# A change to a kernel

A Trainium2 kernel in raw Bass. Each change is traced through the code before it is run; then its result is given, and at the end why.

## The inputs

From the reference program:

~~~python
D_MODEL = 2048
BATCH = 1
SEQ = 256
DEPTH = 4
GRID_W = 64
CTX_LEN = 256
N_MIXERS = 3
EPS = 1e-6
F_GROUPS = 4
M_HEADS = 8
M_DQK = D_MODEL // (2 * M_HEADS)
M_DV = D_MODEL // M_HEADS
M_QK = M_HEADS * M_DQK
M_V = M_HEADS * M_DV
M_CHUNK = 64
M_IN = 2 * M_QK + 3 * M_V + 4 * M_HEADS
A_HEADS = 16
A_KV = 4
A_HD = 128
A_GROUP = A_HEADS // A_KV
A_Q = A_HEADS * A_HD
A_KVW = A_KV * A_HD
A_IN = 2 * A_Q + 2 * A_KVW
A_BLOCK = 128
A_ROT_AXIS = A_HD // 2
ROPE_THETA = 10000.0
N_FNET = (DEPTH + 2) // 3
N_MLSTM = (DEPTH + 1) // 3
N_ATTN = DEPTH // 3
DEPTH_2 = 1
N_HEADS = 16
HEAD_DIM = 64
N_KV = 4
HEADS_PER_KV = N_HEADS // N_KV
ATTN_WIDTH = N_HEADS * HEAD_DIM
KV_WIDTH = N_KV * HEAD_DIM
N_NSA_BRANCHES = 3
CMP_BLOCK = 32
CMP_STRIDE = 16
CMP_HIDDEN = 4 * HEAD_DIM
SEL_BLOCK = 64
N_SEL = 16
N_FORCED_LOCAL = 2
WINDOW = 512
Q_CHUNK = 32
FORCE_BONUS = 1e4
NEG_INF = -1e30
ROPE_THETA_2 = 500000.0
ROPE_DIM = HEAD_DIM // 4
HEAD_OUT_WIDTH = D_MODEL // N_HEADS
def setup_inputs(seed=0):
    out = dict(first_inputs(seed))
    for name, value in second_inputs(seed + 1).items():
        if name != "x":
            out[name + "_2"] = value
    return out
def setup_inputs(seed=0):
    import zlib
    import numpy as np
    out = dict(_drawn_inputs(seed))
    spreads = {}
    factors = {'norm_g': 3.314,
     'mlstm_hn': 8.0,
     'attn_qn': 8.0,
     'attn_kn': 8.0,
     'q_norm_g_2': 8.0,
     'k_norm_cmp_g_2': 8.0,
     'k_norm_slc_g_2': 8.0,
     'k_norm_swa_g_2': 8.0,
     'cmp_pos_emb_k_2': 8.0,
     'cmp_pos_emb_v_2': 6.128,
     'b_router_group_2': 8.0,
     'b_router_expert_2': 5.835}
    for name, (base, spread) in spreads.items():
        noise = np.random.default_rng([zlib.crc32(name.encode()), seed]).standard_normal(out[name].shape)
        drawn = base * np.exp(spread * noise) if base else spread * noise
        out[name] = __import__('jax').numpy.asarray(drawn.astype(out[name].dtype))
    for name, factor in factors.items():
        out[name] = (out[name] * factor).astype(out[name].dtype)
    return out
~~~

## The kernel

This version passes the check below. Parts that the changes do not touch are left out, as marked.

~~~python
import itertools
import numpy as np
import concourse.bass as bass
from concourse import mybir
from contextlib import ExitStack
F32 = mybir.dt.float32
I32 = mybir.dt.int32
F32R = mybir.dt.float32r
BF16 = mybir.dt.bfloat16
ALU = mybir.AluOpType
ACT = mybir.ActivationFunctionType
AX = mybir.AxisListType.X
# ... lines 13 to 25 left out
GC = GP // 4
# ... lines 27 to 32 left out
    def up(self, sig, *names):
        sig.n += sig.step
        for name in names:
            self.now.setdefault(name, []).append((sig.sem, sig.n))
        return sig.sem, sig.step
    def at(self, *names):
        return [t for name in names for t in self.known[name]] if self.known else []
# ... lines 40 to 47 left out
    def wait_ge(self, *tokens):
        for group in tokens:
            for sem, value in group:
                if value > self.seen.get(id(sem), 0):
                    self.seen[id(sem)] = value
                    self.engine.wait_ge(sem, value)
# ... lines 54 to 61 left out
def _program(nc, I, out, stack):
# ... lines 63 to 83 left out
    ADAB = sb("ADAB", [128, 4, 48])
# ... lines 85 to 88 left out
    SML = sb("SML", [128, 640])
# ... lines 90 to 96 left out
    mm_done, hi_done, act_done = sig("mm_done"), sig("hi_done"), sig("act_done")
# ... lines 98 to 112 left out
    L = Ledger()
    place = {}
# ... lines 115 to 125 left out
        at = [0]
# ... lines 127 to 129 left out
            ap = AR[:, at[0] - size:at[0]]
            return ap.rearrange(shape, **kw) if shape else ap
        return carve
    cv = carver()
    F_Z = [*(cv(512) for _ in range(4)), *(AR[:, NAR - 1536 + 512 * i:NAR - 1024 + 512 * i] for i in range(2))]
    F_TMP = [cv(512) for _ in range(2)]
    F_SD = [cv(516, "p (c s n) -> p c s n", c=2, s=2) for _ in range(2)]
    F_Q = [cv(258, "p (s n) -> p s n", s=2) for _ in range(2)]
    F_CT = AR[:, 6668:7180].rearrange("p (c n) -> p c n", c=2)
    cv = carver()
    M_QK = [cv(1024, "p (a n) -> p a n", a=2) for _ in range(2)]
    M_V = cv(4 * 257, "p (t n) -> p t n", t=4)
    M_O = cv(1024, "p (t n) -> p t n", t=4)
    M_HH = cv(1024, "p (t n) -> p t n", t=4)
    M_P = [cv(1536) for _ in range(2)]
    M_E2 = cv(512)
    M_IG, M_LF = M_P[0][:, 0:512], M_P[0][:, 512:1024]
    M_C, M_ONE = M_CS[0:104, 0:512], M_CS[0:104, 512:552]
    M_CU, M_MX, M_E1 = M_P[0][:, 1024:1536], M_P[1][:, 0:512], M_P[1][:, 512:1024]
    M_ACOL = SML[:, 0:160].rearrange("p (t r) -> p t r", t=4)
    M_ECOL = SML[:, 160:320].rearrange("p (t r) -> p t r", t=4)
    M_GB, M_HN = SML[:, 320:321], SML[:, 321:337]
    M_ST = [SML[:, 340 + 16 * i:356 + 16 * i] for i in range(4)]
    M_PC = [0, 512, 1024, 1280]
    M_KEYS = {0: ([0], [0, 1]), 1: ([0, 1], [1]), 2: ([0, 1, 2], [0, 1, 2, 3]), 3: ([0, 1, 2, 3], [0, 1, 3])}
    cv = carver()
    A_VT = cv(2048, "p (t n) -> p t n", t=4)
    cv(2048)
    A_KH, A_KL = (ARR[:, at:at + 2048].rearrange("p (g n) -> p g n", g=4) for at in (2048, 8192))
    A_QH, A_QL = (ARR[:, at:at + 512].rearrange("p (h n) -> p h n", h=2) for at in (10240, 10752))
    A_PM = [cv(1024, "p (t n) -> p t n", t=2) for _ in range(2)]
    A_PT = [cv(1024, "p (s n) -> p s n", s=4) for _ in range(2)]
    A_RAW = A_PM[1].rearrange("p t n -> p (t n)")
    A_TAB = A_PM[0].rearrange("p t n -> p (t n)")
    A_COS, A_SIN = (A_RAW[:, 256 * i:256 * i + 256].rearrange("p (t n) -> p t n", t=2) for i in range(2))
    A_GAIN = [A_RAW[:, 512 + 128 * i:640 + 128 * i].rearrange("p (t n) -> p t n", t=1) for i in range(4)]
    A_CQ, A_SQ = (SML[:, 256 * i:256 * i + 256].rearrange("p (t n) -> p t n", t=2) for i in range(2))
    A_CK, A_SK = (A_TAB[:, 256 * i:256 * i + 256].rearrange("p (t n) -> p t n", t=2) for i in range(2))
    A_TK = A_TAB[:, 512:1024]
    A_KN = [A_PT[i // 2].rearrange("p s n -> p (s n)")[:, 512 * (i % 2):512 * (i % 2) + 512] for i in range(4)]
    A_Z = [[YT[:, 2 * i + tb, 0:256] for tb in range(2)] for i in range(2)]
    A_QR = [[YT[:, 4 + 2 * i + tb, 0:256] for tb in range(2)] for i in range(2)]
    A_TQ = [YT[:, 8 + tb, 0:256] for tb in range(2)]
    A_Y = [YT[:, 10 + i, 0:256] for i in range(2)]
    A_QS = [SML[:, 512 + 4 * i:516 + 4 * i] for i in range(2)]
    A_ST = [[SML[:, 520 + 8 * i + 4 * tb:524 + 8 * i + 4 * tb] for tb in range(2)] for i in range(2)]
    A_KS = SML[:, 536:552]
    A_JUNK = [SQR[i // 4][:, 128 * (i % 4):128 * (i % 4) + 128] for i in range(8)]
# ... lines 178 to 199 left out
    N_KC, N_VC = SML[:, 0:60], SML[:, 60:316].rearrange("p (g d) -> p g d", g=4)
    N_KN, N_PSC = SML[:, 316:320], SML[:, 320:336]
    N_GT = SML[:, 336:432].rearrange("p (t n) -> p t n", t=2)
    N_ST = [SML[:, 432 + 16 * i:448 + 16 * i] for i in range(8)]
# ... lines 204 to 212 left out
    N_SS = [SML[:, 496 + 16 * u:512 + 16 * u] for u in range(3)]
    N_GR = SML[:, 60:252]
# ... lines 215 to 224 left out
    GN = SML[:, 592:640]
    GE, GG = SML[:, 560:576], SML[:, 576:592]
# ... lines 227 to 231 left out
    E_RT, E_R, E_R2 = SML[:, 8:10], SML[:, 10:12], SML[:, 12:14]
    E_LA, E_LB = (M_CS[:, a:a + 12].rearrange("p (t n k) -> p t n k", t=2, n=3) for a in (288, 300))
    E_ORD = SML[:, 96:112].bitcast(I32)
    E_LT = SML[:, 128:168].rearrange("p (t n) -> p t n", t=2)
    E_C = SML[:, 168:521]
    E_RB, E_IDX4, E_IDX16, E_J, E_E32 = E_C[:, 0:20], E_C[:, 20:24], E_C[:, 24:40], E_C[:, 40:56], E_C[:, 56:72]
    E_D480, E_T32, E_BEFORE, E_TOK = E_C[:, 72:88], E_C[:, 88:95], E_C[:, 95:351], E_C[:, 351:353]
    E_SL = SML[:, 521:545].rearrange("p (b n) -> p b n", b=8)
# ... lines 240 to 263 left out
    def tile_of(u, j):
        return landing(u, slice(j, j + 1)).rearrange("p j a n -> p (j a) n" if u == 2 else "p j n -> p (j n)")
# ... lines 266 to 277 left out
        at = 256 * (1 - half) + 32 * (j % 8)
# ... lines 279 to 319 left out
    c2 = SML[:, 0:32]
    S2Q = AR[:, 8204:8718]
    S2 = S2Q[:, 2:514].rearrange("p (k n) -> p k n", n=32)[:, :, 0:2]
    SEL = SML[:, 64:68]
# ... lines 324 to 329 left out
        at = sum(map(len, LATER.values()))
# ... lines 331 to 363 left out
    def tensor_program(e):
# ... lines 365 to 396 left out
        def three(ps, job, wh, wl, c, cols, last=15):
# ... lines 398 to 439 left out
        def first_piece(tag, c0, banks, weight, block, ready, last):
            for c in (c0, c0 + 1):
                for m, ps in enumerate(banks):
                    w.wait_ge(L.at(*ready(c, m)))
                    for part in (0, 1):
                        e.matmul(ps, *weight(part, c - c0, m, block(HH_, c, m)), start=c == 0 and part == 0, stop=False)
            for c in (c0, c0 + 1):
                w.wait_ge(L.at(("h", tag, c)))
                for m, ps in enumerate(banks):
                    i = e.matmul(ps, *weight(0, c - c0, m, block(HL_, c, m)), start=False, stop=c == last)
            return i
        def kproject(tag, jobs, sources, cols, ready="h", between=()):
# ... lines 452 to 454 left out
            def columns(q, s, ms):
# ... lines 456 to 458 left out
                for m in ms:
                    if q == 0:
                        banks.append(acc(jobs[m]))
                    n = slice(128 * m, 128 * m + 128)
# ... lines 463 to 468 left out
            if tag == 2:
                pieces = weights(("out4",), [sources[n] for n in range(8)])
                for q in range(2):
                    columns(q, pieces[q], (0, 1))
                for q, s in enumerate(pieces):
                    columns(q, s, (2, 3) if q < 2 else (0, 1, 2, 3))
# ... lines 475 to 477 left out
            for q, s in enumerate(weights(("first", tag), [sources[n] for n in range(8)])):
# ... lines 479 to 491 left out
                for m in range(0 if q else 4, 4):
                    n = slice(128 * m, 128 * m + 128)
# ... lines 494 to 500 left out
        def tproject(job, sources, tag, cols, bank_of=acc, between=()):
# ... lines 502 to 504 left out
            for q, piece in enumerate([p for src in sources for p in halves(src)]):
# ... lines 506 to 513 left out
                for tb, ps in () if early else zip(tbs, banks):
                    t = slice(128 * tb, 128 * tb + 128)
# ... lines 516 to 555 left out
        def half_sums(tag, part, b):
            ps = bank(b, ("stat", tag, part))
            blocks = [slice(256 * part + 128 * i, 256 * part + 128 * i + 128) for i in range(2)]
# ... lines 559 to 639 left out
        def across(j):
            lg = [place[("lg", tb)] if j else bank(4 + tb, ("lg", tb)) for tb in range(2)]
            w.wait_ge(L.at(("x", "nsa", j), "r_wg"))
            for tb in range(2):
                t = slice(256 + 128 * tb, 384 + 128 * tb)
# ... lines 645 to 648 left out
        def turn_x(j, tx):
            for tb in range(2):
                t = slice(256 + 128 * tb, 384 + 128 * tb)
# ... lines 652 to 685 left out
        def halved(ps, s, tag, g, tb, ks):
            wh, wl = (part_of(W, s).rearrange("p (k n) -> p k n", n=256) for W in (WH, WL))
            w.wait_ge(L.at(("lo", s)))
            t = slice(128 * tb, 128 * tb + 128)
# ... lines 690 to 696 left out
        def first_gates():
# ... lines 698 to 709 left out
            def chunk(c, then={}):
# ... lines 711 to 713 left out
                for k, ps in enumerate(gates):
                    b = slice(128 * k, 128 * k + 128)
# ... lines 716 to 844 left out
        def mlstm():
# ... lines 846 to 855 left out
            ps = acc(("gt",))
# ... lines 857 to 862 left out
            i.then_inc(*L.up(mm_done, ("full", ("gt",))))
            for h in range(8):
# ... lines 865 to 868 left out
                for d in range(2):
                    ps = bank(4 + d, ("cb", h, d))
                    row = 32 * d + h
                    w.wait_ge(L.at("m_c"))
                    e.matmul(ps[:], M_ONE[:, row:row + 1].to_broadcast([104, 128]), M_C, start=True,
                             stop=True).then_inc(*L.up(mm_done, ("full", ("cb", h, d))))
                for k in range(4):
                    c0 = 0 if k < 2 else 256
                    ps = bank(6 + k % 2, ("S", h, k))
                    w.wait_ge(L.at(("qe", h), ("ke", h)))
                    e.matmul(ps[:, 0:512 - c0], qk[:, 1, 128 * k:128 * k + 128], qk[:, 0, c0:512], start=True,
                             stop=True).then_inc(*L.up(mm_done, ("full", ("S", h, k)), ("qk_used", h)))
# ... lines 881 to 888 left out
                for tb in range(4):
                    for d in range(2):
                        ps = bank(4 + (2 * tb + d) % 4, ("pv", h, tb, d))
                        ks = M_KEYS[tb][d]
                        for m, k in enumerate(ks):
                            c = M_PC[k] + 128 * tb - (0 if k < 2 else 256)
                            w.wait_ge(L.at(("p", h, k, d), ("ve", h), ("one", "v")))
                            i = e.matmul(ps[:, 0:257], M_P[d][:, c:c + 128], M_V[:, k, :], start=m == 0,
                                         stop=m == len(ks) - 1)
                        i.then_inc(*L.up(mm_done, ("full", ("pv", h, tb, d)), ("p_used", h), ("v_used", h)))
# ... lines 899 to 909 left out
        def attn():
# ... lines 911 to 924 left out
            def scores(h):
                j = h // 2
                w.wait_ge(L.at(("aql", j), ("akl", h // 4)))
                for tb in range(2):
                    ps = wrk(("as", h, tb))
                    t, g = slice(128 * tb, 128 * tb + 128), h // 4
# ... lines 931 to 943 left out
            def values(h):
                g = slice(128 * (h // 4), 128 * (h // 4) + 128)
                ps = wrk(("ao", h))
                w.wait_ge(L.at(("pt", h), ("av", "e")))
                for tb in range(2):
                    t = slice(128 * tb, 128 * tb + 128)
# ... lines 950 to 983 left out
                def at():
                    turn_keys(g)
                    turn_keys(g + 1)
# ... lines 987 to 993 left out
        def nsa():
# ... lines 995 to 1080 left out
            fill = N_FILL()
            def go(n):
                for _ in range(n):
                    if fill:
                        kind, *x = fill.pop(0)
# ... lines 1086 to 1176 left out
        def moe():
# ... lines 1178 to 1196 left out
            def late(half):
                ps = bank(7, ("e_late", half))
                w.wait_ge(L.at("e_late"))
                for b in range(4 * half, 4 * half + 4):
                    s = slice(128 * b, 128 * b + 128)
# ... lines 1202 to 1329 left out
    def scalar_program(e):
# ... lines 1331 to 1359 left out
        def root(tag, n):
# ... lines 1361 to 1364 left out
            e.activation(RT[:, 0:n // 128], ps[:, 0:n // 128], ACT.Sqrt, bias=EPSC[:], scale=1.0 / 2048).then_inc(
                *L.up(act_done, ("root", tag), *([] if tag == 3 else [("free", ("stat", tag))])))
            if tag == 3:
                e.activation(RT[:, 2:4], ps[:, 2:4], ACT.Sqrt, bias=EPSS[:], scale=1.0 / 2048).then_inc(
                    *L.up(act_done, ("root", tag), ("free", ("stat", tag))))
        def half_root(tag, part):
            w.wait_ge(L.at(("full", ("stat", tag, part)), ("table", tag)))
            e.activation(RT[:, 2 * part:2 * part + 2], place[("stat", tag, part)][:, 0:2], ACT.Sqrt, bias=EPSC[:],
# ... lines 1373 to 1381 left out
        def shifted(tag, j, i, cols, free):
# ... lines 1383 to 1387 left out
            e.activation(HH_[:, j, a:b], mo, ACT.Identity, bias=sh, scale=1.0).then_inc(
                *L.up(act_done, ("hh", tag, m)))
            if on_pool(cols, j, v):
                w.wait_ge(L.last(act_done))
                e.activation(mo, mo, ACT.Identity, bias=sh, scale=1.0).then_inc(*L.up(act_done, ("mo2", tag, m)))
        def split_norm(tag, before):
            def high(j, part):
                shifted(tag, j, part, ALL, [("full", ("out", before, 15, part))])
            def last_square(part, ready):
                w.wait_ge(L.at(("sum", before, 13), ready))
                t = slice(256 * part, 256 * part + 256)
# ... lines 1399 to 1420 left out
        def first_norm():
# ... lines 1422 to 1427 left out
            for u in range(8):
# ... lines 1429 to 1434 left out
                for j in (2 * u, 2 * u + 1):
# ... lines 1436 to 1441 left out
                    for i, ((a, b), v) in enumerate(segments(ALL)):
                        w.wait_ge(L.at(("mo", 0, 2 * j + i), mod(0, 0, j)))
                        e.activation(HH_[:, j, a:b], MOR[(2 * j + i) % 4], ACT.Identity, bias=MOD[:, 0, j, v:v + 1],
# ... lines 1445 to 1473 left out
        def outproject(tag, sq, free):
            w.wait_ge(L.at(*free))
            lag = 1
            for n in range(NB + lag):
# ... lines 1478 to 1491 left out
                if tag == "nsa" and n == NB:
                    w.wait_ge(L.at(("full", ("stat", "nsa"))), L.last(act_done))
                    e.activation(E_RT, place[("stat", "nsa")][:, 0:2], ACT.Sqrt, bias=EPSC[:], scale=1.0 / 2048).then_inc(
# ... lines 1495 to 1526 left out
        e.activation(SML[:, 32:64], c2, ACT.Tanh, scale=0.5).then_inc(*L.up(act_done, "tc2"))
        w.wait_ge(L.at("const"))
        e.activation(SML[:, 68:69], EPSC[:], ACT.Sqrt, scale=1.0).then_inc(*L.up(act_done))
# ... lines 1530 to 1538 left out
        def fnet(tag, before, jj, cols, free):
# ... lines 1540 to 1588 left out
            if tag == 3:
                w.wait_ge(L.at("ge2"))
                e.activation(GE, GE, ACT.Sqrt, bias=EPSC[:], scale=1.0).then_inc(*L.up(act_done, "ge"))
# ... lines 1592 to 1595 left out
        def mlstm():
            split_norm(1, 0)
            along(("first", 1))
            r = slice(0, 40)
            ps = place[("m_g",)]
            w.wait_ge(L.at(("full", ("m_g",)), "mlstm"))
            e.activation(M_IG[r], ps[0:40, :], ACT.Identity, bias=M_GB[0:40], scale=1.0).then_inc(
                *L.up(act_done, "m_ig"))
            e.activation(M_LF[r], ps[64:104, :], ACT.Identity, bias=M_GB[64:104], scale=1.0).then_inc(
# ... lines 1605 to 1608 left out
            e.activation(M_E1[r], M_E1[r], ACT.Exp, scale=-1.0).then_inc(*L.up(act_done))
            w.wait_ge(L.last(act_done))
            e.activation(M_E1[r], M_E1[r], ACT.Ln, bias=ONE[r, 0:1], scale=1.0).then_inc(*L.up(act_done, "m_ln"))
# ... lines 1612 to 1624 left out
                    *L.up(act_done, ("ke", h), ("free", ("k", h))))
            def vo(h):
                along(("vo", h))
                w.wait_ge(L.at(("full", ("vo", h))))
                if h:
                    w.wait_ge(L.at(("o_used", h - 1)))
                for tb in range(4):
                    e.activation(M_O[:, tb, :], place[("vo", h, tb)][:, 256:512], ACT.Tanh, scale=0.5).then_inc(
                        *L.up(act_done, ("oe", h), ("oe", h, tb), ("free", ("vo", h, tb))))
            def z_(n):
                if n:
                    along(("z", n))
                if n == 15:
                    for m in range(4):
                        split_y(1, m, ALL, [("full", ("z", 15))])
                gate(("z", n), 512, M_E2, [("ysq", 7)] if n == 15 else [("gated", 1, n - 1)] if n % 2 else
                     [("ysq", n // 2 - 1)] if n else [])
            q_(0)
            k_(0)
            z_(0)
            cut_to(plan[("vo", 0)][0] + 6)
# ... lines 1646 to 1658 stand in the diff
                    elif k == 1 and h < 7:
                        z_(2 * h + 1)
                    elif k == 2 and h < 7:
                        q_(h + 1)
                    elif k == 3 and h < 7:
                        k_(h + 1)
                if h:
                    w.wait_ge(L.at(("hh_used", h - 1)))
                for tb in range(4):
                    w.wait_ge(L.at(("pvs", h, tb, 0)))
                    e.activation(M_HH[:, tb, :], place[("pv", h, tb, 0)][:, 0:256], ACT.Copy,
                                 scale=M_ST[2 * tb % 4][:, 0:1]).then_inc(
                        *L.up(act_done, ("pvx", h, tb), ("free", ("pv", h, tb, 0))))
                s = M_ST[h % 4]
                w.wait_ge(L.at(("yo", h), ("gated", 1, 2 * h + 1 if h < 7 else 14)))
                for tb in range(4):
                    if tb >= 2:
                        w.wait_ge(L.last(act_done))
                    e.activation(M_E2[:, 256 * (tb % 2):256 * (tb % 2) + 256], M_HH[:, tb, :], ACT.Square, scale=1.0,
                                 accum_out=s[:, 4 + tb:5 + tb]).then_inc(*L.up(act_done, ("ysq", h)))
                w.wait_ge(L.last(act_done))
                e.activation(s[:, 8:12], s[:, 4:8], ACT.Sqrt, bias=EPSC[:], scale=1.0 / 256).then_inc(
# ... lines 1681 to 1692 left out
        def attn():
# ... lines 1694 to 1709 left out
            e.activation(A_KS, A_KS, ACT.Sqrt, bias=EPSC[:], scale=1.0 / 128).then_inc(*L.up(act_done, "ks"))
# ... lines 1711 to 1735 left out
            def root_of(j):
                w.wait_ge(L.at(("qsum", j)))
                e.activation(A_QS[j % 2], A_QS[j % 2], ACT.Sqrt, bias=EPSQ[:], scale=1.0).then_inc(
# ... lines 1739 to 1745 left out
            def exponentials(h):
                if h >= 2:
                    w.wait_ge(L.at(("pm_used", h - 2)))
                for tb in range(2):
# ... lines 1750 to 1752 left out
                    e.activation(A_PM[h % 2][:, tb, :], place[("as", h, tb)][:], ACT.Exp, bias=s[:, 1:2],
                                 scale=A_QS[h // 2 % 2][:, n:n + 1], accum_out=s[:, 2:3]).then_inc(
                        *L.up(act_done, ("ax", h, tb), ("free", ("as", h, tb))))
            def turned(h):
# ... lines 1757 to 1759 left out
                e.activation(A_PT[h % 2][:, 2:4, :], place[("at", h, 1)].rearrange("p (s n) -> p s n", s=2), ACT.Copy,
                             scale=1.0).then_inc(*L.up(act_done, ("pt", h), ("free", ("at", h, 1))))
# ... lines 1762 to 1826 left out
        def nsa():
# ... lines 1828 to 1833 left out
            def rope_root(job, n=256):
                w.wait_ge(L.at(("full", ("r1", *job))))
                e.activation(N_RQ[:, 0:n], place[("r1", *job)][:, 0:n], ACT.Sqrt, bias=EPSC[:],
# ... lines 1837 to 1843 left out
            def roots(u):
                w.wait_ge(L.at(("ss", u, 0), ("ss", u, 1)))
                e.activation(N_SS[u], N_SS[u], ACT.Sqrt, bias=EPSC[:], scale=1.0 / 64).then_inc(
# ... lines 1847 to 1925 left out
            fill = N_FILL()
            def go(n):
                for _ in range(n):
                    if fill:
                        kind, *x = fill.pop(0)
# ... lines 1931 to 1938 left out
            e.activation(SML[0:15, 60:316], place[("vc2",)][0:15, 0:256], ACT.Copy, scale=0.5).then_inc(
                *L.up(act_done, "n_vc", ("free", ("vc2",))))
            for tb in range(2):
                go(2)
                w.wait_ge(L.at(("cmx", tb)))
                e.activation(N_CMP[:, tb, :], N_CMP[:, tb, :], ACT.Exp, scale=ISC).then_inc(
                    *L.up(act_done, ("cme", tb)))
            def exponentials(p):
                for i in range(2):
                    h = 2 * p + i
                    for tb in range(2):
# ... lines 1950 to 1953 left out
                        for br in range(2):
                            e.activation(P[:, br, :], P[:, br, :], ACT.Exp, bias=s[:, 2 + br:3 + br], scale=ISC,
# ... lines 1956 to 1981 left out
        def moe():
# ... lines 1983 to 1989 left out
            def first_exp():
                for tb in range(2):
                    w.wait_ge(L.at("e_log"))
                    e.activation(E_S[:, 80 + 4 * tb:84 + 4 * tb], E_LT[:, tb, 0:4], ACT.Exp, bias=E_S[:, 88 + tb:89 + tb],
                                 scale=1.0, accum_out=E_S[:, 90 + tb:91 + tb]).then_inc(*L.up(act_done, "e_exp"))
                e.activation(E_S[:, 92:94], E_S[:, 94:96], ACT.Exp, scale=1.0).then_inc(*L.up(act_done, "e_exp"))
# ... lines 1996 to 2059 left out
    def vector_program(e):
# ... lines 2061 to 2066 left out
        def tt(o, a, b, op, *names):
            e.tensor_tensor(o, a, b, op).then_inc(*done(*names))
        def ts(o, a, s1, s2, op0, op1, *names):
            e.tensor_scalar(o, a, s1, s2, op0, op1).then_inc(*done(*names))
# ... lines 2071 to 2074 left out
        def copy(o, a, *names):
            e.tensor_copy(o, a).then_inc(*done(*names))
# ... lines 2077 to 2092 left out
        def ada_block(l, b, sides=(0, 1)):
            for half in sides:
                a = ada[0]
                ada[0] += 1
                k = slice(1024 * half, 1024 * half + 1024)
# ... lines 2098 to 2115 left out
        def ada_finish(l, part, b0, b1):
            p = slice(16 * part + b0, 16 * part + b1)
# ... lines 2118 to 2147 left out
        def mod_of(c):
            l, g = divmod(c, N1)
            turned = place[("adt", c)][:, 0:GP].rearrange("p (b j) -> p b j", j=4)
            bias = lambda b: ADAB[:, l, b].rearrange("p (b a) -> p b a", a=1).to_broadcast([128, GC, 2])
            p, q = slice(GC * g, GC * g + GC), slice(16 + GC * g, 16 + GC * g + GC)
            w.wait_ge(L.at(("full", ("adt", c))))
            tt(MOD[:, l, q, :], turned[:, :, 2:4], bias(q), ALU.add)
            tt(MOD[:, l, p, :], turned[:, :, 0:2], bias(p), ALU.add, ("mod", l, 0, g), ("free", ("adt", c)))
# ... lines 2156 to 2174 left out
        def first_norm():
# ... lines 2176 to 2182 left out
            for u in range(8):
# ... lines 2184 to 2206 left out
                if u == 1:
                    w.wait_ge(L.at(("full", ("sc", 1, 2))))
                    copy(SCB[:, 1, 1024:1536], place[("sc", 1, 2)][:], ("scb", 1, 2), ("free", ("sc", 1, 2)))
# ... lines 2210 to 2256 left out
        def last_half(tag):
            job, t = ("out", tag, 15, 1), slice(256, 512)
# ... lines 2259 to 2263 left out
        def split_norm(tag, before):
            settle(tag, 1)
            late = []
            def scale(j, part):
                m, t = 2 * j + part, slice(256 * part, 256 * part + 256)
# ... lines 2269 to 2275 left out
            def low():
                j, part = late.pop(0)
                m, t = 2 * j + part, slice(256 * part, 256 * part + 256)
# ... lines 2279 to 2313 left out
        def square_sum(tag, n):
            w.wait_ge(L.at(("sq", tag, n)), L.last(dve_done))
            r, x = (RS, SQR[n % 2]) if tag in ("x0", 0, 1, 3) else (RA, SQR[n % 2][:, 0:256])
            if n == 0:
                copy(r, x, ("sum", tag, n))
# ... lines 2319 to 2323 left out
        def outproject(tag, cols):
# ... lines 2325 to 2327 left out
            for n in range(NB):
# ... lines 2329 to 2370 left out
                if tag == "nsa" and n == 12:
                    w.wait_ge(L.at("moe"))
                    copy(E_ONE, ONE[:])
                    copy(E_UPP, JUNK[:, 640:768], "moe_r")
# ... lines 2375 to 2392 left out
        stt(SML[:, 32:64], SML[:, 32:64], 1.0, c2, ALU.add, ALU.mult)
        w.wait_ge(L.last(dve_done), L.at("const"))
        scaled(S2, SML[:, 32:64].rearrange("p (k v) -> p k v", v=2), 0.5, ALU.mult, "s2")
        for n in range(NB - 1):
            square_sum("x0", n)
        for v, q in ((0, 0), (0, 2), (1, 0)):
            w.wait_ge(L.at(("full", ("sc", v, q))))
            copy(SCB[:, v, 512 * q:512 * q + 512], place[("sc", v, q)][:], ("scb", v, q), ("free", ("sc", v, q)))
# ... lines 2401 to 2489 left out
        def mlstm():
# ... lines 2491 to 2495 left out
            r = slice(0, 40)
# ... lines 2497 to 2500 left out
            copy(M_ONE[r], IDN[r, 0:40])
            copy(M_ONE[64:104], IDN[r, 0:40])
# ... lines 2503 to 2525 left out
            copy(M_C[r], M_E1[r])
# ... lines 2527 to 2533 left out
                    bg(2 if n else 0)
                else:
                    for m in range(4):
                        split_y(1, m, ALL)
                gate(("z", n), YT[:, n, :], M_E2, ("gated", 1, n))
                if n == 15:
                    for m in range(4, 9):
                        split_y(1, m, ALL)
            def vo(h):
                along(("vo", h))
                w.wait_ge(L.at(("full", ("vo", h))))
                if h:
                    w.wait_ge(L.at(("v_used", h - 1)))
                for tb in range(4):
                    w.wait_ge(L.at(("oe", h, tb)))
                    copy(M_V[:, tb, 0:256], place[("vo", h, tb)][:, 0:256], ("ve", h), ("free", ("vo", h, tb)))
            def along_vo(h, first):
                for q in range(first, 8):
                    cut_to(plan[("vo", h)][0] + q + NP)
                    bg(2 if q in (2, 5) and h else 1)
            z_(0)
# ... lines 2555 to 2572 stand in the diff
                        p = M_P[d][:, M_PC[k]:M_PC[k] + 512 - c0]
                        w.wait_ge(L.at(("pa", h, k, d), ("full", ("S", h, k))))
                        tt(p, p, place[("S", h, k)][:, 0:512 - c0], ALU.mult, ("p", h, k, d), ("free", ("S", h, k)))
                    if k == 0 and h:
                        z_(2 * h)
                    elif k == 1 and h < 7:
                        z_(2 * h + 1)
                    elif k == 2 and h < 7:
                        along(("q", h + 1))
                        bg(2)
                    elif k == 3 and h < 7:
                        along(("k", h + 1))
                for tb in range(4):
                    for d in range(2):
                        ps = place[("pv", h, tb, d)]
                        s = M_ST[(2 * tb + d) % 4][:, 0:1]
                        w.wait_ge(L.at(("full", ("pv", h, tb, d))))
                        stt(s, ps[:, 256:257], -1.0, M_ECOL[:, tb, 32 * d + h:32 * d + h + 1], ALU.mult, ALU.max)
                        w.wait_ge(L.last(dve_done))
                        tt(s, ps[:, 256:257], s, ALU.max)
                        w.wait_ge(L.last(dve_done))
                        recip(s, s, ("pvs", h, tb, d))
                        if d:
                            w.wait_ge(L.last(dve_done), L.at(("pvx", h, tb)))
                            stt(M_HH[:, tb, :], ps[:, 0:256], s, M_HH[:, tb, :], ALU.mult, ALU.add,
                                ("free", ("pv", h, tb, d)))
                w.wait_ge(L.last(dve_done), L.at(("oe2", h)))
# ... lines 2600 to 2619 left out
        def attn():
# ... lines 2621 to 2637 left out
            for q in range(8):
                cut_to(s0 + q + NP)
                if q == 0:
                    for tb in range(4):
                        copy(A_VT[:, tb, :], place[("av", tb)][:], ("av", "e"), ("free", ("av", tb)))
# ... lines 2643 to 2697 left out
            def turned(h):
# ... lines 2699 to 2705 left out
                copy(A_PT[h % 2][:, 0:2, :], place[("at", h, 0)].rearrange("p (s n) -> p s n", s=2), ("pt", h),
                     ("free", ("at", h, 0)))
            def values(h):
# ... lines 2709 to 2711 left out
                for tb in range(2):
                    t = slice(128 * tb, 128 * tb + 128)
# ... lines 2714 to 2805 left out
        def nsa():
# ... lines 2807 to 2812 left out
            def angles():
                w.wait_ge(L.at("pos", "nsa_c"))
                copy(N_PF, N_PI)
# ... lines 2816 to 2822 left out
                copy(N_KF, N_KI)
# ... lines 2824 to 2827 left out
                ts(N_RR, N_RR, PI_F, -PI_F, ALU.min, ALU.max, "rr")
            def tables():
                w.wait_ge(L.at("sin", "cos"))
                c, s = (x[:, 0:32].rearrange("p (t n) -> p t n", t=2) for x in (N_COS, N_SIN))
                copy(N_TC[:, 0, :, :], c)
                scaled(N_TC[:, 1, :, 0:8], s[:, :, 0:8], -1.0, ALU.mult)
                copy(N_TC[:, 1, :, 8:16], s[:, :, 8:16])
                for g in range(4):
                    copy(N_CC[0][:, g, :], N_COS[:, 32:47])
                    copy(N_CC[1][:, g, :], N_SIN[:, 32:47], "ccs")
            def by_64(ap):
                return ap.rearrange("p (h n) -> p h n", n=64)
            def sums(u, job):
                if u:
                    w.wait_ge(L.at(("qn_used", u - 1)))
                for tb in range(2):
# ... lines 2844 to 2849 left out
                    else:
                        for br in range(2):
                            gain = N_GR[:, 64 + 64 * br:128 + 64 * br].rearrange("p (a n) -> p a n", a=1)
                            b = slice(256 * br, 256 * br + 256)
# ... lines 2854 to 2873 left out
            def turned_heads(u):
                w.wait_ge(L.at(("full", ("nq", u, 1))))
                copy(N_QB[:, 4 * u + 2:4 * u + 4, :], place[("nq", u, 1)].rearrange("p (n t) -> p n t", n=2), ("qb", u),
                     ("free", ("nq", u, 1)))
            def strides(i):
                w.wait_ge(L.at("w2", ("xst", "fin"), ("t2", i)))
                for u in range(2):
                    for g in range(4):
                        copy(N_MV[i][:, 8 * u:8 * u + 8, 15 * g:15 * g + 15].rearrange("p r n -> p n r"),
                             N_KD[i][:, g, :].rearrange("p (m r) -> p m r", r=16)[:, u:u + 15, 0:16:2],
                             ("mv", i))
                copy(N_MV[i][:, :, 60:61], N_POS[:, i, :].rearrange("p (j a) -> p j a", a=1), ("mv", i))
# ... lines 2886 to 2898 left out
            for i, name in enumerate(("n_kc", "n_vc")):
                for b in range(2):
                    w.wait_ge(L.at(("full", (name, b))))
                    copy(N_KR[i][:, b, :], place[(name, b)][:, 0:256], ("kr", i), ("free", (name, b)))
            s0 = plan[("n_q", 0)][0]
            for q in range(8):
# ... lines 2905 to 2907 left out
                elif q == 3:
                    w.wait_ge(L.at("rabs"))
                    ts(N_KF, N_KF, -1.0, float(np.pi / 2), ALU.mult, ALU.add, "rcos")
# ... lines 2911 to 2952 left out
            for q in range(8):
# ... lines 2954 to 2961 left out
                elif q == 7:
                    hidden_out(1, 1)
                    w.wait_ge(L.at(("full", ("nk", 1)), ("t2", 1)))
                    copy(N_KR[1], place[("nk", 1)].rearrange("p (g t) -> p g t", g=2), ("kr", 3),
# ... lines 2966 to 2968 left out
            for tb in range(2):
                copy(N_VV[:, tb, :], place[("n_v", 2 + tb)][:], ("n_v", "e"), ("free", ("n_v", 2 + tb)))
# ... lines 2971 to 2973 left out
            ts(g48, g48, 0.5, 0.5, ALU.mult, ALU.add, "gsig")
# ... lines 2975 to 2983 left out
            def pool_in(n):
# ... lines 2985 to 2988 left out
                copy(u, ps[:, 256:512])
# ... lines 2990 to 2995 left out
            fill = N_FILL()
            def go(n):
                for _ in range(n):
                    if fill:
                        kind, *x = fill.pop(0)
# ... lines 3001 to 3011 left out
            copy(SML[:, 336:432], place[("gtr",)][:, 0:96], ("free", ("gtr",)))
# ... lines 3013 to 3036 left out
            def join(heads):
                pooled = sum(1 for kind, *x in N_FILL()[:len(N_FILL()) - len(fill)] if kind == "out")
# ... lines 3039 to 3077 left out
            def pair_out(p):
                w.wait_ge(L.at(("full", ("no", p)), *([("ot_used", p - 1)] if p else [])))
                copy(N_OT, place[("no", p)][:, 0:256], ("ot", p), ("free", ("no", p)))
# ... lines 3081 to 3086 left out
            for p in range(8):
                for i in range(2):
# ... lines 3089 to 3091 left out
                    copy(T[:, 2, :], B[:, 0:256], ("npt", h), ("free", ("nb", h)))
                    copy(T[0:15, 3, :], B[0:15, 256:512], ("npt", h), ("free", ("nb", h)))
# ... lines 3094 to 3122 left out
        def moe():
# ... lines 3124 to 3153 left out
            ts(off, group, 1e30, -1e30, ALU.mult, ALU.add)
# ... lines 3155 to 3205 left out
            copy(E_ORD, order_in, "ord")
# ... lines 3207 to 3214 left out
            for half, s in ((0, slot_of), (1, slot_on)):
                n = slice(512 * half, 512 * half + 512)
# ... lines 3217 to 3232 left out
            def late_1():
# ... lines 3234 to 3245 left out
                copy(mixed[:, :, 2], E_TOK)
# ... lines 3247 to 3250 left out
                copy(E_LA[:, :, :, 0], mixed)
                then()
                copy(E_LB[:, :, 1, 0], apart)
# ... lines 3254 to 3256 left out
            def scales(half):
                w.wait_ge(L.at(("full", ("e_late", half))))
                b = slice(4 * half, 4 * half + 4)
# ... lines 3260 to 3268 left out
            def copies(u, which):
                for j in which:
# ... lines 3271 to 3277 left out
                    copy(out, source, ("e_dyn", u, j), ("e_copied", u))
# ... lines 3279 to 3284 left out
            def hidden_in(half):
                w.wait_ge(L.at(("full", ("e_ht", half, 1))))
                copy(E_HT[:, 1, 512 * half:512 * half + 512], place[("e_ht", half, 1)][:], ("e_hs", half), ("free", ("e_ht", half, 1)))
# ... lines 3288 to 3296 left out
            def add_last(u):
# ... lines 3298 to 3301 left out
                else:
                    copy(E_SUM, place[("e_last", u)][:], *names)
# ... lines 3304 to 3343 left out
    def gpsimd_program(e):
# ... lines 3345 to 3357 left out
                        *done(("h", tag, j), ("hm", tag, m)))
        load("ident", (IDN[:], "ident"))
        e.memset(S2Q, 0.0).then_inc(*done("const"))
        e.memset(ONE[:], 1.0).then_inc(*done("const"))
        e.memset(EPSC[:], EPS).then_inc(*done("const"))
        e.memset(EPSS[:], EPS * EPS).then_inc(*done("const"))
        e.memset(EPSQ[:], 128 * EPS).then_inc(*done("const"))
        load("first", (ADAB[:], "ada_b"), (NG[:], "norm_g"), (SEL, "sel"))
        e.memset(MSK[:], 1.0).then_inc(*done())
        w.wait_ge(L.last(pool_done))
        e.memset(MSK[0:1, :], 0.0).then_inc(*done())
        w.wait_ge(L.last(pool_done))
        e.tensor_scalar(NMSK[:], MSK[:], -1.0, 0.0, ALU.mult, ALU.add).then_inc(*done("const"))
        w.wait_ge(L.at(("adap_used", 15)))
        load("gains", (GN, "gains"))
        load("ct0", (F_CT, "dft_t"))
        load("mlstm", (M_GB, "m_bg"), (M_HN, "m_hn"))
        def mlstm():
            modnorm(1, ALL)
            def vo(h):
                w.wait_ge(L.at(("oe", h)))
                e.tensor_scalar(M_O[:], M_O[:], 0.5, 0.5, ALU.mult, ALU.add).then_inc(*done(("oe2", h)))
            vo(0)
            for h in range(8):
                for k in range(4):
                    g0 = 128 * k - (0 if k < 2 else 256)
                    for d in range(2):
                        pd = M_P[d][:, M_PC[k] + g0:M_PC[k] + g0 + 128]
                        sg = 1 if d == 0 else -1
                        w.wait_ge(L.at(("pe", h, k, d)))
                        e.affine_select(out=pd, in_=pd, compare_op=ALU.is_ge, fill=0.0, base=0,
                                        pattern=[[sg, 128]], channel_multiplier=-sg).then_inc(
                            *done(("pa", h, k, d)))
                if h < 7:
                    vo(h + 1)
        def attn():
            w.wait_ge(L.at(("x", 1, 15)))
            load("attn", (A_RAW[:, 0:256], "cos1"), (A_RAW[:, 256:512], "sin1"), (A_RAW[:, 512:1024], "qkn"))
            modnorm(2, ALL)
        def gainnorm(tag, dst):
            for j in range(1, NB, 2):
                w.wait_ge(L.at(("hh", tag, j)))
                hi, lo = dst(j)
                e.tensor_tensor(lo, MOR[j % 4], hi, ALU.subtract).then_inc(*done(("h", tag, j), ("hm", tag, j)))
        def nsa():
            w.wait_ge(L.at(("full", ("out", 3, 15)), ("x", 3, 15)))
            load("masks", (MC[:, 3072:3552], "cm_add"), (MC[:, 3552:4032], "cm_mul"), (MC[:, 2048:3072], "cnt"),
                 (JUNK[:, 0:768], "masks"))
            load("pos", (N_PI, "positions"))
            load("nsa_c", (N_CST[:, 0:273], "nsa_c"), (N_KN, "nsa_kn"), (N_PSC, "pool_s"), (N_GR, "nsa_gr"))
            load("w2", (N_W2, "w2"), (N_POS, "pos"))
            gainnorm("nsa", lambda j: (HHF[:, j, 256:512], HL_[:, j, 256:512]))
            w.wait_ge(*(L.at(("h", "nsa", j)) for j in range(NB)))
            for i in range(2):
                w.wait_ge(L.at(("kr", i)))
                for par in range(2):
                    p = slice(64 * par, 64 * par + 64)
# ... lines 3415 to 3463 left out
    def sync_program(e):
        w = Once(e)
        at = [plan["split"][plan["first"][3]], 0]
        passed = set()
        def load_expert(u, i):
            w.wait_ge(L.at(*dead_before(u)))
            source = I["e_w"][8 * u + i]
            if u == 2:
                k = slice(4 * (i % 4), 4 * (i % 4) + 4)
                place, source = E_XS[:, i // 4, k, 256:512], source.rearrange("p (j n) -> p j n", n=256)
            else:
                place, source = landing(u, slice(2 * i, 2 * i + 2)), source.rearrange("p (j n) -> p j n", n=512)
# ... lines 3476 to 3507 left out
        for kind, *x in plan["sp"]:
# ... lines 3509 to 3518 left out
            elif kind == "rows":
                q = slice(512 * x[0], 512 * x[0] + 512)
# ... lines 3521 to 3660 left out
    full = np.zeros((128, 128))
# ... lines 3662 to 3670 left out
def layout(x, c, ctx, c_ctx, ada_w, ada_b, norm_g, fnet_w_gate, fnet_w_out, mlstm_w_in,
# ... lines 3672 to 3711 left out
    for at, src in ((0, 0), (64, 8), (32, 16), (96, 24)):
# ... lines 3713 to 3731 left out
    at = [0]
# ... lines 3733 to 3767 left out
    gu = np.concatenate([w_expert_gate_2[0], w_expert_up_2[0]], 2).reshape(8, 2, 16, 128, 512).transpose(2, 0, 3, 1, 4).copy()
# ... lines 3769 to 3784 left out
~~~

## The check

Each version is built for the chip and then run in the instruction-level simulator with its race detector on. The run must end, and the outputs must be finite and agree with the reference within bounds. A version can fail by a data race, a semaphore race, a deadlock, NaN or inf, wrong values, a read of memory that it has not written, or a refusal by the build. The simulator fills memory that was never written with NaN and refuses most reads of bytes that still belong to an earlier tile.

## Change 1, to the kernel above

~~~diff
--- before.py
+++ after.py
@@ -1646,13 +1646,17 @@
             w.wait_ge(L.at("m_c", "m_a"))
             e.activation(M_MX[r], M_MX[r], ACT.Exp, scale=-1.0).then_inc(*L.up(act_done, "m_e"))
             vo(0)
+            w.wait_ge(L.at("columns"))
             for h in range(8):
+                if h:
+                    w.wait_ge(L.at(("p_used", h - 1)))
                 for k in range(4):
-                    n = 512 if k < 2 else 256
+                    c0 = 0 if k < 2 else 256
                     for d in range(2):
-                        p = M_P[d][:, M_PC[k]:M_PC[k] + n]
-                        w.wait_ge(L.at(("pt", h, k, d)))
-                        e.activation(p, p, ACT.Exp, scale=1.0).then_inc(*L.up(act_done, ("pe", h, k, d)))
+                        w.wait_ge(L.at(("full", ("cb", h, d))))
+                        e.activation(M_P[d][:, M_PC[k]:M_PC[k] + 512 - c0], place[("cb", h, d)][:, c0:512], ACT.Exp,
+                                     bias=M_ACOL[:, k, 32 * d + h:32 * d + h + 1], scale=1.0).then_inc(
+                            *L.up(act_done, ("pe", h, k, d), *([("free", ("cb", h, d))] if k == 3 else [])))
                 for k in range(4):
                     if k == 0 and h:
                         z_(2 * h)
@@ -2555,18 +2559,9 @@
             along_vo(0, 3)
             vo(0)
             w.wait_ge(L.at(("full", ("gt",))))
-            copy(SML[:, 0:320], place[("gt",)][:, 0:320], ("free", ("gt",)))
+            copy(SML[:, 0:320], place[("gt",)][:, 0:320], "columns", ("free", ("gt",)))
             w.wait_ge(L.last(dve_done))
             for h in range(8):
-                w.wait_ge(L.at(*(("full", ("cb", h, d)) for d in range(2))))
-                if h:
-                    w.wait_ge(L.at(("p_used", h - 1)))
-                for k in range(4):
-                    c0 = 0 if k < 2 else 256
-                    for d in range(2):
-                        p = M_P[d][:, M_PC[k]:M_PC[k] + 512 - c0]
-                        ts(p, place[("cb", h, d)][:, c0:512], M_ACOL[:, k, 32 * d + h:32 * d + h + 1], 0.0,
-                           ALU.add, ALU.min, ("pt", h, k, d), *([("free", ("cb", h, d))] if k == 3 else []))
                 for k in range(4):
                     for d in range(2):
                         c0 = 0 if k < 2 else 256
~~~

### Trace

1. The diff, in order.
   - Scalar, before the head loop: adds a wait on "columns".
   - Scalar, per head: adds a wait on ("p_used", h-1). Exp now reads PSUM ("cb", h, d) (bank 4+d), takes a bias column from M_ACOL (SML), writes M_P[d], and raises ("pe", h, k, d). At k == 3 it also raises ("free", ("cb", h, d)).
   - Vector: the copy into SML[:, 0:320] also raises "columns".
   - Vector: the block that waited on cb and p_used, and wrote min(cb + a, 0) under ("pt", h, k, d), is gone.

2. Is M_ACOL written before its first read? `copy(SML[:, 0:320], place[("gt",)][:, 0:320], "columns", ...)` covers SML 0:160, which is M_ACOL. Scalar waits for "columns" before head 0. The copy is the only writer shown for that range, and it runs once. At h=7, d=1 the column is 39, inside 40. The read is covered for every head.

3. Are the shapes and operands legal? For k=0,1, c0=0, so 512 columns go to M_P offsets 0 and 512. For k=2,3, c0=256, so 256 columns go to offsets 1024 and 1280. The last ends at 1536, the size of the carve. The source `[:, c0:512]` has equal length. ScalarE may read PSUM, and a [128,1] per-partition bias is what ACTIVATE takes, according to the Trainium skill's ScalarE page. It computes func(scale*in + bias), so this is exp(cb + a).

4. M_P[0] and M_P[1] also held M_IG, M_LF, M_CU, M_MX and M_E1. Can Scalar's first Exp overwrite these while they are still read? "columns" is raised by a copy that waits for ("full", ("gt",)), which is raised after the turning matmuls. Vector's earlier reads come before that copy in its strict FIFO, on the same counted dve_done semaphore. M_C and M_ONE, which feed the cb matmuls, sit in M_CS. The removed Vector write stood behind the same copy, and Scalar now stands behind it explicitly.

5. Reuse of M_P between heads. At h=1 Scalar waits for ("p_used", 0), whose tokens are the pv matmuls of all tb and d, the last being tb=3, d=1. Those matmuls waited for ("p", 0, k, d), raised by Vector's product, which waited for ("pa", 0, k, d) from gpsimd. Head 0's readers and writers are therefore finished for each block the matmuls use. Are all k, d products covered? M_KEYS gives d=0 keys 0,1,2,3 over the tiles, and d=1 keys 0,1,2,3. All eight appear. The same holds at h=7 with p_used of 6.

6. What did the removed Vector waits also order? Vector's next writes to M_P wait for ("pa", h, k, d) and ("full", ("S", h, k)). "pa" follows gpsimd's wait on "pe", which follows Scalar's waits on cb and p_used. The later M_ST and M_HH writes wait for full pv of the same head. M_ECOL is covered by Vector's own wait after the copy. Nothing on the printed lines loses its order.

7. PSUM banks. cb in banks 4 and 5 has one reader now, Scalar. Its free token moves to the k=3 activation, after the k=0,1,2 reads in the same FIFO, one per d. The next tenants are pv tiles: (0,0) in bank 4 and (0,1) in bank 5. They are taken through `bank(...)`, whose body is left out but which serves every tenant. pv also waits for p, hence for pe at every k it uses. S in banks 6 and 7 keeps its Vector reader.

8. Could there be a cycle? Scalar at head h formerly waited for pt, which itself needed cb and p_used of h-1; now it waits for these directly, at the same program place. PE issues pv(h-1) before cb(h). The free tokens of pv(h-1) come from Scalar's pvx and Vector's stt, both in the previous head's body. At h=0, "columns" comes after Vector's vo(0), which needs oe from Scalar's vo(0), and that stands before the new wait. No cycle closes.

9. The minimum with 0 is gone. Do used entries depend on it? M_C and the columns look like a stabilised exponent, a key term minus a running maximum; the lines that form them are partly left out. Allowed key/query pairs would then have exponents of at most 0 apart from rounding, so the clamp changes them by a rounding step. The bound on wrong values is hardly touched.

10. Masked pairs can have positive exponents, since the maximum does not include them. In the diagonal 128 columns, gpsimd's `affine_select` with fill=0.0 replaces them before Vector's product. It selects, so an inf there becomes 0 and no inf*0 arises.

11. Masked blocks off the diagonal are not selected: k=1, d=0, queries 0:128, and k=0, d=1, queries 128:256, among others. They can hold large values, multiplied by S by Vector. Do they reach a matmul? For tb=0, d=0 the keys are [0]; for tb=1, d=1 they are [1]; tb=2, d=0 uses [0,1,2]; tb=3, d=1 uses [0,1,3]. k=3, tb=2, d=0 and k=2, tb=3, d=1 are skipped. Each such block is exactly the one never read, so even an inf stays dead.

12. Can it be inf at all? The distance reaches 255 tokens, and fp32 exp overflows near 88, so a mean forget decay above about 0.35 per token would do it. The gate bias and weights are in left-out lines. The stated check demands finite outputs, which step 11 protects; an objection to a dead intermediate is the open risk.

13. Weighing. Synchronisation, banks, shapes and bias ownership close. The riskiest new access is Scalar's write into M_P over the old gate rows and the previous head, closed by `w.wait_ge(L.at("columns"))` and the p_used wait. The residual risk is an overflowed exponential in discarded blocks. The forecast is a pass, with inf on the way as the alternative.

Verdict before the run: it passes the check (chance of passing: 66 in 100).

### Result

The version produced NaN or inf.

~~~text
NonfiniteError: dt.float32@PS5_set:[[512, 128], [1, 512]]_acted has 430 nonfinite elements, 0.6561279296875%
~~~

## Trying a fix

Step 12 names it. PS5_set is bank 5, the ("cb", h, 1) tile; 512 columns mean k=0 or 1; "_acted" is the unclamped Exp, infinite in 430 elements. This repair clamps before Exp, still on Scalar, diagonals included, hence Relu of the negated sum.

~~~diff
--- before.py
+++ after.py
@@ -1655,7 +1655,10 @@
                     for d in range(2):
                         w.wait_ge(L.at(("full", ("cb", h, d))))
-                        e.activation(M_P[d][:, M_PC[k]:M_PC[k] + 512 - c0], place[("cb", h, d)][:, c0:512], ACT.Exp,
-                                     bias=M_ACOL[:, k, 32 * d + h:32 * d + h + 1], scale=1.0).then_inc(
-                            *L.up(act_done, ("pe", h, k, d), *([("free", ("cb", h, d))] if k == 3 else [])))
+                        p = M_P[d][:, M_PC[k]:M_PC[k] + 512 - c0]
+                        e.activation(p, place[("cb", h, d)][:, c0:512], ACT.Relu,
+                                     bias=M_ACOL[:, k, 32 * d + h:32 * d + h + 1], scale=-1.0).then_inc(
+                            *L.up(act_done, *([("free", ("cb", h, d))] if k == 3 else [])))
+                        w.wait_ge(L.last(act_done))
+                        e.activation(p, p, ACT.Exp, scale=-1.0).then_inc(*L.up(act_done, ("pe", h, k, d)))
                 for k in range(4):
                     if k == 0 and h:
@@ -2560,5 +2563,6 @@
             vo(0)
             w.wait_ge(L.at(("full", ("gt",))))
-            copy(SML[:, 0:320], place[("gt",)][:, 0:320], "columns", ("free", ("gt",)))
+            ts(SML[:, 0:160], place[("gt",)][:, 0:160], -1.0, 0.0, ALU.mult, ALU.add, "columns")
+            copy(SML[:, 160:320], place[("gt",)][:, 160:320], ("free", ("gt",)))
             w.wait_ge(L.last(dve_done))
             for h in range(8):
~~~

Relu of -cb - a, then Exp with scale -1.0, equals exp(min(cb + a, 0)), so no result exceeds 1, on or off the diagonal. The in-place Exp waits for the Relu, and "cb" is freed after its last PSUM read. The risks are a left-out reader of M_ACOL that expects the old sign, and an ordering fault that the early stop hid. Both look unlikely, since the printed readers and waits close. Chance of passing: 85 in 100.

The patched version passed the check.

The run confirms that a clamp before Exp removes the nonfinite results and that no left-out reader of `M_ACOL` upsets the checked outputs; the patched version was not run on a chip. It does not show that the diagonals overflowed. The patch cures the fault: each stored exponential is at most 1. It gives up the single activation per block for Relu, a wait and Exp.

## Why change 1 failed

The deciding rule is the check's: it lists "NaN or inf" as a failure of its own, and the run rejected an activation's result, although an inf in its masked entries never reaches the outputs. The kernel before the change was protected by Vector's `0.0, ALU.add, ALU.min`, which bounded masked pairs as well. By the code, `M_KEYS` never reads the masked off-diagonal blocks, and `affine_select` fills the masked diagonal half before the product, so an inf in those entries never reaches the outputs and only the checker objects. The message does not say which entries the 430 are. That they are masked ones is inferred: the lines that form the exponent are partly left out, but the versions that clamp the sum at 0 agree with the reference, which would be unlikely if used pairs had exponents near 88.

The trace in hindsight. Step 12 reached the fault and then set it aside. "The stated check demands finite outputs, which step 11 protects" assumed that a dead intermediate goes unchecked. The check does ask for finite outputs, but it also lists "NaN or inf" without limiting it to them, so its wording did not grant that exemption.

Step 10's finding that the select turns inf into 0 is right for the product but too late for the activation that makes the inf. Step 9 judged the removed minimum on allowed pairs, while the pairs that it most likely had to bound were the masked ones.

Step 12 also tied overflow to forget decay over 255 tokens alone. The exponent is cb + a; if the left-out lines form it with a running maximum that does not cover masked keys, as step 9 reads them, input-gate differences likely add to it. The patched version needs no estimate of either, because it clamps the sum. Step 13 ranked this risk below a pass.

Step 2 is also false in calling the copy "the only writer shown for that range": `e.activation(SML[:, 32:64], c2, ACT.Tanh, scale=0.5)` and Vector's `stt(SML[:, 32:64], ...)` write columns of it earlier, though the wait on "columns" still orders the copy before the bias read. The patched version passed with the change's "columns" and p_used waits in place, so the run showed no second fault.

To carry over. When a change removes a clamp before Exp and masks only afterwards, bound the exponent of the masked pairs too, because this check rejects an inf in an activation's result even if it never reaches the outputs.
